# A change to a kernel

A Trainium2 kernel in raw Bass. Each change is traced through the code before it is run; then its result is given, and at the end why.

## The inputs

From the reference program:

~~~python
D_MODEL = 2048
BATCH = 1
SEQ = 256
DEPTH = 1
D_RNN = 2048
RNN_BLOCKS = 16
RNN_BLOCK_W = D_RNN // RNN_BLOCKS
CONV_W = 4
LRU_C = 8.0
HEAD_DIM = 128
HEADS_PER_GROUP = 8
DILATED_GROUPS = ((128, 1), (512, 4), (2048, 16))
N_GROUPS = len(DILATED_GROUPS)
N_ATTN_HEADS = N_GROUPS * HEADS_PER_GROUP
D_QKV = N_ATTN_HEADS * HEAD_DIM
D_ATTN_OUT = HEADS_PER_GROUP * HEAD_DIM
ATTN_BLOCK = 128
ROPE_THETA = 500000.0
ROT_DIM = HEAD_DIM // 4
NORM_EPS = 1e-6
SPLIT_SIZES = (D_RNN, D_RNN, D_QKV, D_QKV, D_QKV, D_ATTN_OUT, D_MODEL, D_MODEL)
D_IN_TOTAL = 2 * D_RNN + 3 * D_QKV + D_ATTN_OUT + 2 * D_MODEL
DEPTH_2 = 2
CTX_LEN = 256
GRID_W = 64
D_MIX = D_MODEL
ATT_WIDTH = D_MIX // 2
POOL_WIDTH = D_MIX // 4
CONV_WIDTH = D_MIX - ATT_WIDTH - POOL_WIDTH
ATT_HEADS = 8
ATT_HD = ATT_WIDTH // (2 * ATT_HEADS)
ATT_VD = 2 * ATT_HD
POOL_WINDOWS = (2, 4, 8, 16)
POOL_GROUPS = len(POOL_WINDOWS)
POOL_GD = POOL_WIDTH // POOL_GROUPS
CONV_K = 31
Q_BLOCK = 128
EPS = 1e-6
def setup_inputs(seed=0):
    out = dict(first_inputs(seed))
    for name, value in second_inputs(seed + 1).items():
        if name != "x":
            out[name + "_2"] = value
    return out
def setup_inputs(seed=0):
    import zlib
    import numpy as np
    out = dict(_drawn_inputs(seed))
    spreads = {}
    factors = {'b_rg': 8.0,
     'b_ig': 8.0,
     'ln_post_g': 3.881,
     'b_mod_2': 4.352,
     'norm_g_2': 5.092,
     'lambda_q1_2': 6.335,
     'lambda_k1_2': 6.06,
     'lambda_q2_2': 7.448,
     'lambda_k2_2': 64.0,
     'subln_g_2': 23.649,
     'pool_scale_2': 8.0,
     'b_dw_2': 34.087,
     'conv_ln_g_2': 32.185,
     'conv_ln_b_2': 64.0}
    for name, (base, spread) in spreads.items():
        noise = np.random.default_rng([zlib.crc32(name.encode()), seed]).standard_normal(out[name].shape)
        drawn = base * np.exp(spread * noise) if base else spread * noise
        out[name] = jnp.asarray(drawn.astype(out[name].dtype))
    for name, factor in factors.items():
        out[name] = (out[name] * factor).astype(out[name].dtype)
    return out
~~~

## The kernel

This version passes the check below. Parts that the changes do not touch are left out, as marked.

~~~python
from contextlib import ExitStack
import math
import concourse.bass as bass
from concourse import mybir
F32 = mybir.dt.float32
F32R = mybir.dt.float32r
ALU = mybir.AluOpType
ACT = mybir.ActivationFunctionType
AX = mybir.AxisListType
ds = bass.ds
P = 128
T = 256
NT = T // P
D = 2048
KT = D // P
CH = 512
EPS = 1e-6
D_RNN = 2048
HG = 8
# ... lines 20 to 24 left out
AG_COL = V_COL + D_QKV
GR_COL = AG_COL + HG * P
GA_COL = GR_COL + D
TAPS1 = 4
SCALE1 = float(P) ** -0.5
LK, SK = 4, 2
NLOAD, NSPLIT = 4, 4
IT1 = 4
# ... lines 33 to 40 stand in the diff
HP = H2 // 2
POOL_W = D // 4
GD = POOL_W // 4
TAPS2 = 31
HALO = TAPS2 // 2
PADW = 16
# ... lines 47 to 54 left out
        self.sem, self.base, self.n = sem, 0, 0
    def link(self, ins):
        ins.then_inc(self.sem, 1)
        self.n += 1
        return self.base + self.n
    def wait(self, eng, value=None):
# ... lines 61 to 63 left out
        self.per = per
# ... lines 65 to 68 left out
def build_program(nc, t, out):
    with ExitStack() as ctx:
        KB = 1024
        base = nc.sbuf_base + (-nc.sbuf_base) % 64
        def at(name, off, shape, dt=F32):
            return nc.alloc_sbuf_tensor_at(name, shape, dt, offset=base + off)
        def sem(name):
            return ctx.enter_context(nc.semaphore(name))
        raw = at("raw", 0, [P, NLOAD, LK, CH])
        w_hi = at("w_hi", 32 * KB, [P, NSPLIT, SK, CH], F32R)
        w_lo = at("w_lo", 48 * KB, [P, NSPLIT, SK, CH], F32R)
# ... lines 80 to 82 left out
        cols_b = at("cols_b", c0 + 1024, [P, P])
# ... lines 84 to 90 left out
        h_hi = at("h_hi", regH, [P, KT, T], F32R)
        h_lo = at("h_lo", regH + 16 * KB, [P, KT, T], F32R)
        u_hi = at("u_hi", regU, [P, KT, T], F32R)
        u_lo = at("u_lo", regU + 16 * KB, [P, KT, T], F32R)
        o_hi = at("o_hi", regO, [P, HG, T], F32R)
        o_lo = at("o_lo", regO + 8 * KB, [P, HG, T], F32R)
        rt = 152 * KB
# ... lines 98 to 110 left out
        sg = at("sg", o3, [P, 4, T])
# ... lines 112 to 119 left out
        m_hi = at("m_hi", rt, [P, KT, T], F32R)
        m_lo = at("m_lo", rt + 16 * KB, [P, KT, T], F32R)
        sig = at("sig", rt + 32 * KB, [P, NT, CH])
        mm = at("mm", rt + 36 * KB, [P, NT, CH])
        mt = at("mt", rt + 40 * KB, [P, NT, CH])
# ... lines 125 to 127 left out
        y_tc = at("y_tc", regU, [P, NT, D])
        x_res = at("x_res", regU + 16 * KB, [P, NT, D])
        g_bc = at("g_bc", regO, [P, D])
        rows_a = at("rows_a", rt + 24 * KB, [P, P])
        rows_b = at("rows_b", rt + 24 * KB + 512, [P, P])
# ... lines 133 to 150 stand in the diff
        stg = at("stg", rt, [P, NT, CH])
        stg2 = at("stg2", rt + 4 * KB, [P, NT, CH])
# ... lines 153 to 178 left out
        gbc = at("gbc", rt + 8 * KB, [P, D])
        ytmp = at("ytmp", rt, [P, NT, CH])
# ... lines 181 to 187 stand in the diff
        LAM, NRM, CV, CCV, BDW, PSC = 0, 16, 48, 64, 80, 88
        raw_ready = [sem(f"raw_ready{i}") for i in range(NLOAD)]
        hi_ready, lo_ready, split_used = (sem(n) for n in ("hi_ready", "lo_ready", "split_used"))
        const_in, x_in, rows_in = sem("const_in"), sem("x_in"), sem("rows_in")
        colsT, cols_ready, sp_ready, spn_ready = sem("colsT"), sem("cols_ready"), sem("sp_ready"), sem("spn_ready")
# ... lines 193 to 196 left out
        roped, qkT_ps, qkT_sb, scores_ps, masked, negmax, probs = (
            sem(n) for n in ("roped", "qkT_ps", "qkT_sb", "scores_ps", "masked", "negmax", "probs"))
        pT_ps, pT_sb, pv_ps, og_ready, oT_ps, oT_hi, oT_lo = (
            sem(n) for n in ("pT_ps", "pT_sb", "pv_ps", "og_ready", "oT_ps", "oT_hi", "oT_lo"))
# ... lines 201 to 203 left out
        gate_read, branch_read, merged, mT_ps, m_hi_r, m_lo_r = (
            sem(n) for n in ("gate_read", "branch_read", "merged", "mT_ps", "m_hi_r", "m_lo_r"))
        y_dve, y_act, out_done = sem("y_dve"), sem("y_act"), sem("out_done")
# ... lines 207 to 212 left out
            def at(self, name, value):
                use = self.use - (name == "roped")
                return self.sems[name], self.totals[name] * use + value
# ... lines 216 to 223 stand in the diff
            xr_in=32, ev_act=STRAIGHT + 2 * HP, ev_dve=STRAIGHT + 2 * HP,
# ... lines 225 to 230 left out
        STREAMS = [("c0", 0, 1, False, True), ("x0", 0, 0, True, True), ("c1", 1, 1, False, False), ("x1", 1, 0, True, True)]
        whole = uses("s", WHOLE, 3)
        ST = [whole[0], whole[1], uses("ctx", dict(xr_in=32, ev_act=4, ev_dve=4, kT_ps=2, kT_sb=4), 1)[0], whole[2]]
        w1 = t["w_in"][0]
        def ktiles(w, lg, cols):
            return w[lg * LK * P:(lg + 1) * LK * P, cols].rearrange("(k p) n -> p k n", p=P)
        def load(sp, lg0, n, first_use, pieces):
            slot = n % NLOAD
            if not first_use:
# ... lines 240 to 250 stand in the diff
            return pieces
        class Turns:
            def __init__(self, start, turn, per):
                assert start % 8 == 0 and per % 8 == 0
                self.sg = start + turn * per
                self.lg = start // 2 + turn * (per // 2)
                self.uses = start // 8 + turn * (per // 8)
        def hi(act, q, n, fresh=False):
            slot = (n // 2) % NLOAD
            if n % 2 == 0:
                act.wait_ge(raw_ready[slot], 32 * (q.uses + n // 8 + 1))
            if not fresh:
                act.wait_ge(split_used, q.sg + (n - NSPLIT + 1))
            act.activation(w_hi[:, n % NSPLIT], raw[:, slot, (n % 2) * SK:(n % 2) * SK + SK],
                           ACT.Copy).then_inc(hi_ready, 1)
        def lo(dve, q, n):
            slot = (n // 2) % NLOAD
            dve.wait_ge(hi_ready, q.sg + (n + 1))
            dve.tensor_tensor(w_lo[:, n % NSPLIT], raw[:, slot, (n % 2) * SK:(n % 2) * SK + SK],
                              w_hi[:, n % NSPLIT].bitcast(F32), ALU.subtract).then_inc(lo_ready, 1)
        def products(pe, q, n, pair, k0, a_hi, a_lo, start, stop):
            pe.wait_ge(lo_ready, q.sg + (n + 1))
            s = n % NSPLIT
            for k in range(SK):
                for m in range(NT):
                    tok = slice(m * P, (m + 1) * P)
                    b, e = start and k == 0, stop and k == SK - 1
                    pe.matmul(acc[pair][m][:, :], a_hi[:, k0 + k, tok], w_hi[:, s, k], start=b, stop=False)
                    pe.matmul(acc[pair][m][:, :], a_hi[:, k0 + k, tok], w_lo[:, s, k], start=False, stop=False)
                    last = pe.matmul(acc[pair][m][:, :], a_lo[:, k0 + k, tok], w_hi[:, s, k], start=False, stop=e)
            last.then_inc(split_used, 1)
        Q1 = lambda turn: Turns(0, turn, SG1)
# ... lines 283 to 299 stand in the diff
        lam_init = [0.8 - 0.6 * math.exp(-0.3 * l) for l in range(LAYERS)]
        block = ctx.enter_context(nc.Block())
        @block.sync
        def _(sp):
# ... lines 304 to 325 left out
            def iteration(it, first):
# ... lines 327 to 332 left out
                for c in range(CH1):
                    for g in range(4):
                        if c in ranges:
                            cols = [ds(b + 256 * it, 256) for b in ranges[c]]
                            pieces = two_ranges(w1, g, cols)
                        else:
                            pieces = halves(w1, g, ds((0 if c == 0 else D_RNN) + CH * it, CH))
                        load(sp, q.lg, 4 * c + g, first and c == 0, pieces)
                    if c == 0:
                        gate_weights(it, first)
# ... lines 343 to 366 stand in the diff
                if not whole:
                    for c in range(4):
                        for g in range(4):
                            load(sp, QA(s).lg, 4 * c + g, False, halves(w, g, slice(K2 + CH * c, K2 + CH * (c + 1))))
                    return
                for c, col in enumerate((AC, BC, UP, GP, GC)):
                    for g in range(4):
                        load(sp, QA(s).lg, 4 * c + g, False, halves(w, g, slice(col, col + CH)))
                with sp.Fori(0, HP) as p:
                    for c, cols in enumerate(((0, K2), (V2, G2))):
                        for g in range(4):
                            load(sp, QP(s, p).lg, 4 * c + g, False, two_ranges(w, g, [ds(b + 256 * p, 256) for b in cols]))
                with sp.Fori(0, NCH // 2) as i2:
# ... lines 380 to 402 stand in the diff
                    pool.wait_ge(y_act, NCH)
                else:
                    pool.wait_ge(*ST[1].at("res", 2 * NCH * NT))
                    pool.wait_ge(*ST[1].at("sink", 32))
                    pool.wait_ge(*ST[1].at("conv", 4))
                pool.dma_start(rows_c[0:TAPS2 * 4, :], t["w_dw_2"][l].rearrange("j (k p) -> (j k) p", p=P)).then_inc(M["wdw_in"], 16)
                for i, name in enumerate(("lambda_q1_2", "lambda_k1_2", "lambda_q2_2", "lambda_k2_2")):
# ... lines 410 to 425 stand in the diff
                    pool.wait_ge(y_dve, NCH + NT)
                    for m in range(NT):
                        pool.dma_start(x_mid[m * P:(m + 1) * P, :], x_res[:, m]).then_inc(x1_out, 16)
                    src = t["ctx_2"][0]
                elif s == 1:
                    pool.wait_ge(x1_out, 32)
                    src = x_mid
                elif s == 2:
                    src = c_mid
# ... lines 435 to 451 left out
                def link(ins):
                    nonlocal n
                    ins.then_inc(S["win"], 1)
                    n += 1
                    pool.wait_ge(*S.at("win", n))
# ... lines 457 to 477 left out
            def ends(s):
# ... lines 479 to 483 left out
                pool.dma_start(lng[:, :], t["conv_ln_g_2"][l:l + 1].to_broadcast([P, CH])).then_inc(S["fin_in"], 16)
                pool.dma_start(lnb[:, :], t["conv_ln_b_2"][l:l + 1].to_broadcast([P, CH])).then_inc(S["fin_in"], 16)
                pool.wait_ge(*S.at("yc_lo", 1))
                src = t["ctx_2"][0] if s == 0 else x_mid
# ... lines 488 to 495 stand in the diff
                    dst = out
                else:
                    pool.wait_ge(*S.at("res", 2 * NCH * NT))
                    dst = c_mid if s == 0 else x_mid
# ... lines 500 to 506 stand in the diff
            ends(0)
            source(1)
# ... lines 509 to 515 stand in the diff
# ... lines 516 to 518 left out
        def _(pe):
# ... lines 520 to 675 left out
            pe.wait_ge(u_lo_r, IT1)
            def t_merged(n):
                pe.wait_ge(merged, 2 * n + 2)
                for j in range(4):
                    for m in range(NT):
# ... lines 681 to 745 stand in the diff
# ... lines 746 to 757 left out
            def stream(s):
# ... lines 759 to 914 left out
                with pe.Fori(0, NCH // 2) as i2:
                    q = QO(s, i2)
                    for half in range(2):
                        if half == 0:
                            pe.wait_ge(*S.at("res", 2 * NT * (2 * i2)))
                        else:
# ... lines 921 to 934 stand in the diff
# ... lines 935 to 938 left out
        def _(act):
# ... lines 940 to 1066 left out
            softmax_exp(last_it)
# ... lines 1068 to 1094 stand in the diff
                act.activation(xr[:, m], y_tc[:, m], ACT.Square, accum_out=small[:, m:m + 1]).then_inc(ss_ready, 1)
            act.wait_ge(ms_ready, 2)
# ... lines 1097 to 1114 stand in the diff
                S = ST[s]
# ... lines 1116 to 1134 left out
            def stream(s):
# ... lines 1136 to 1269 left out
                act.activation(u_hi[:, 12:16, :], ycv[:, :, :], ACT.Copy).then_inc(S["yc_hi"], 1)
                with act.Fori(0, NCH // 2) as i2:
                    for n in range(16):
                        hi(act, QO(s, i2), n)
# ... lines 1274 to 1289 stand in the diff
            stream(3)
            act.wait_ge(*ST[3].at("res", 2 * NCH * NT))
# ... lines 1292 to 1296 left out
        def _(dve):
# ... lines 1298 to 1332 left out
            def seq(ins):
                step.link(ins)
                step.wait(dve)
# ... lines 1336 to 1505 left out
            row_max(last_it)
# ... lines 1507 to 1542 stand in the diff
                step.link(dve.scalar_tensor_tensor(out=y_tc[:, m], in0=y_tc[:, m], scalar=small[:, 6 + m:7 + m],
                                                   in1=g_bc[:, :], op0=ALU.mult, op1=ALU.mult))
            step.wait(dve)
            for m in range(NT):
# ... lines 1547 to 1572 stand in the diff
                dve.tensor_reduce(sm[:, 0:2], lamv[:, 0:4:2], AX.X, ALU.add).then_inc(M["lam_p"], 1)
                dve.wait_ge(*M.at("lam_e", 1))
                seq(dve.tensor_tensor(sm[:, 4:5], sm[:, 3:4], sm[:, 2:3], ALU.subtract))
                seq(dve.tensor_scalar(sm[:, 4:5], sm[:, 4:5], lam_init[l], None, ALU.subtract))
# ... lines 1577 to 1585 stand in the diff
                for n in range(32):
                    lo(dve, q, n)
                    if n in (11, 19):
                        c = n // 8 - 1
                        dve.wait_ge(split_used, STR_SG[s] + 8 * (c + 1))
# ... lines 1591 to 1598 left out
            def stream(s):
# ... lines 1600 to 1651 left out
                    dve.tensor_tensor(u_lo[:, k, :], pair_of(X[2]), u_hi[:, k, :].bitcast(F32), ALU.subtract).then_inc(S["o_lo"], 1)
# ... lines 1653 to 1805 left out
                def residual(n, half):
# ... lines 1807 to 1809 left out
                        dve.tensor_tensor(ytmp[:, m], acc[half][m][:, :], gbc[:, c], ALU.mult).then_inc(S["res"], 1)
                    dve.wait_ge(*S.at("res", 2 * NT * n + NT))
                    for m in range(NT):
                        dve.tensor_tensor(xo[:, m, c], xo[:, m, c], ytmp[:, m], ALU.add).then_inc(S["res"], 1)
                with dve.Fori(0, NCH // 2) as i2:
                    for n in range(16):
                        lo(dve, QO(s, i2), n)
# ... lines 1817 to 1828 stand in the diff
            stream(3)
# ... lines 1830 to 1835 left out
def constants():
# ... lines 1837 to 1854 left out
    tok = np.arange(T)
# ... lines 1856 to 1862 stand in the diff
    return {"axial_table": axial, "mod_select": select, "window_reciprocals": recip, "identity": np.eye(P, dtype=np.float32), "rope_table": rope, "dilated_masks": masks}
# ... lines 1864 to 1881 left out
~~~

## The check

Each version is built for the chip and then run in the instruction-level simulator with its race detector on. The run must end, and the outputs must be finite and agree with the reference within bounds. A version can fail by a data race, a semaphore race, a deadlock, NaN or inf, wrong values, a read of memory that it has not written, or a refusal by the build. The simulator fills memory that was never written with NaN and refuses most reads of bytes that still belong to an earlier tile.

## Change 1, to the kernel above

~~~diff
--- before.py
+++ after.py
@@ -33,8 +33,21 @@
 CH1 = 7
 SG1 = CH1 * KT // SK
 LG1 = SG1 // 2
-SG2 = 28
 NCH = D // CH
+BIG2, MODS2 = 28, 48
+SG2 = BIG2 + MODS2
+SELW = 40
+MCH = 12
+ORDER2 = []
+for _g in range(SG2 // 2):
+    _big = [k * (SG2 // 2 - 1) // (BIG2 // 2) for k in range(BIG2 // 2)]
+    _n = sum(p < _g for p in _big)
+    ORDER2 += [(_g in _big, 2 * (_n if _g in _big else _g - _n) + j) for j in range(2)]
+BODY2 = [(big, i + half * (0 if big else MODS2)) for half in range(2) for big, i in ORDER2]
+def big_at(half, i):
+    return half * SG2 + ORDER2.index((True, i))
+def mod_at(c):
+    return BODY2.index((False, 8 * c + 7))
 LAYERS = 2
 ATT = D // 2
 H2 = 8
@@ -133,18 +146,18 @@
         cm = c0 + 1792
         wdw = at("wdw", cm, [P, TAPS2 * 4])
         rope2 = at("rope2", cm + 512, [P, 2, NT, 32])
-        modcol = at("modcol", cm + 1024, [P, 3 * KT, 2])
-        acol = at("acol", cm + 1408, [P, KT])
-        sel = at("sel", cm + 1472, [P, 2])
-        smod = at("smod", cm + 1536, [P, KT, 4], F32R)
-        scs = at("scs", cm + 1792, [P, 2 * KT])
-        lamv = at("lamv", cm + 1920, [P, 4, 64])
-        subln2 = at("subln2", cm + 2944, [P, 2, P])
-        sm = at("sm", cm + 3968, [P, 64])
-        bns = at("bns", cm + 4224, [P, NT, 6])
-        rows_c = at("rows_c", rt + 50 * KB, [P, P])
-        modchunk = at("modchunk", rt + 32 * KB, [P, 2, CH])
-        mrow = at("mrow", rt + 36 * KB, [P, 2, CH])
+        modcol = at("modcol", cm + 1024, [P, LAYERS * 2 * KT, 2])
+        acol = at("acol", cm + 1536, [P, KT])
+        sel = at("sel", cm + 4416, [P, SELW])
+        smod = at("smod", cm + 1664, [P, KT, 4], F32R)
+        scs = at("scs", cm + 1920, [P, 2 * KT])
+        lamv = at("lamv", cm + 2048, [P, 4, 64])
+        subln2 = at("subln2", cm + 3072, [P, 2, P])
+        sm = at("sm", cm + 4096, [P, 64])
+        bns = at("bns", cm + 4352, [P, NT, 6])
+        rows_c = at("rows_c", rt + 52 * KB, [P, P])
+        modchunk = at("modchunk", rt + 44 * KB, [P, 2, CH])
+        mrow = at("mrow", rt + 48 * KB, [P, 2, CH])
         kc = at("kc", regO, [P, H2, T])
         vc = at("vc", regO + 8 * KB, [P, NT, H2 * P])
         H = KB // 2
@@ -181,7 +194,7 @@
         fbc = at("fbc", regO, [P, D])
         x_mid = nc.dram_tensor("x_mid", (T, D), F32, kind="Internal").ap()
         c_mid = nc.dram_tensor("c_mid", (T, D), F32, kind="Internal").ap()
-        m_mid = nc.dram_tensor("m_mid", (2, 3 * D), F32, kind="Internal").ap()
+        m_mid = nc.dram_tensor("m_mid", (LAYERS, 2, D), F32, kind="Internal").ap()
         acc = [[ctx.enter_context(nc.psum_tensor(f"acc{a}{b}", [P, CH], F32)) for b in range(NT)] for a in range(2)]
         X = [ctx.enter_context(nc.psum_tensor(f"aux{a}", [P, CH], F32)) for a in range(4)]
         LNPRE, CONVW, CONVB, BRG, BIG = 0, 16, 80, 96, 112
@@ -216,8 +229,10 @@
         def uses(prefix, totals, count):
             sems = {n: sem(f"{prefix}_{n}") for n in totals}
             return [Signals(sems, totals, i) for i in range(count)]
-        MOD = uses("mod", dict(bias_in0=16 * 6, bias_in1=16 * 6, chunk=12, cols_ps=12, rows_ps=12, cols=12, rows=12, rows_out0=16 * 6, rows_out1=16 * 6,
-                               wdw_in=16, wdw_ps=1, small_in=96, lam_p=1, lam_e=1), LAYERS)
+        mod_chunk, mod_sel, mod_read = sem("mod_chunk"), sem("mod_sel"), sem("mod_read")
+        bias_in = [sem(f"bias_in{i}") for i in range(2)]
+        gate_out = [sem(f"gate_out{i}") for i in range(2)]
+        MOD = uses("mod", dict(wdw_in=16, wdw_ps=1, small_in=96, lam_p=1, lam_e=1), LAYERS)
         cv_sig, smod_r = sem("cv_sig"), sem("smod_r")
         cm_in, x1_out, res1_in, final_in = sem("cm_in"), sem("x1_out"), sem("res1_in"), sem("final_in")
         WHOLE = dict(
@@ -240,11 +255,10 @@
                 sp.wait_ge(lo_ready, 2 * (lg0 + n - NLOAD) + 2)
             for dst, src in pieces(slot):
                 sp.dma_start(dst, src).then_inc(raw_ready[slot], 16)
+        def whole_rows(src):
+            return lambda slot: [(raw[:, slot, 2 * j:2 * j + 2, :], src[:, 2 * j:2 * j + 2, :]) for j in (1, 0)]
         def halves(w, lg, cols):
-            def pieces(slot):
-                src = ktiles(w, lg, cols)
-                return [(raw[:, slot, 2 * j:2 * j + 2, :], src[:, 2 * j:2 * j + 2, :]) for j in (1, 0)]
-            return pieces
+            return whole_rows(ktiles(w, lg, cols))
         def two_ranges(w, lg, cols):
             def pieces(slot):
                 return [(raw[:, slot, :, 256 * j:256 * (j + 1)], ktiles(w, lg, cols[j])) for j in range(2)]
@@ -283,17 +297,14 @@
         S2 = IT1 * SG1
         Q2 = lambda turn: Turns(S2, turn, 2 * SG2)
         S3 = S2 + NCH * SG2
-        Q3 = lambda turn: Turns(S3, turn, 8)
+        Q3 = Turns(S3, 0, 8)
         at_sg = S3 + NCH * 8
-        MOD_SG, STR_SG = [], []
+        STR_SG = []
         for k in range(LAYERS):
-            MOD_SG.append(at_sg)
-            at_sg += 12 * 8
             for whole in (True, True) if k == 0 else (False, True):
                 STR_SG.append(at_sg)
                 at_sg += (STRAIGHT * 8 + HP * SGP + NCH * 8) if whole else 4 * 8
         END_SG = at_sg
-        QM = lambda l, i2: Turns(MOD_SG[l], i2, 16)
         QA = lambda s: Turns(STR_SG[s], 0, 8)
         QP = lambda s, p: Turns(STR_SG[s] + STRAIGHT * 8, p, SGP)
         QO = lambda s, i2: Turns(STR_SG[s] + STRAIGHT * 8 + HP * SGP, i2, 16)
@@ -343,24 +354,22 @@
             iteration(0, True)
             with sp.Fori(1, IT1) as it:
                 iteration(it, False)
-            def out_chunk(q, half, n):
-                for i, (w, count, col) in enumerate(((w1, 4, GR_COL), (t["w_rnn_out"][0], 4, 0),
-                                                     (w1, 4, GA_COL), (t["w_attn_out"][0], 2, 0))):
-                    at0 = (0, 4, 8, 12)[i]
-                    for g in range(count):
-                        load(sp, q.lg, 14 * half + at0 + g, False, halves(w, g, ds(col + CH * n, CH)))
             with sp.Fori(0, NCH // 2) as i2:
-                for half in range(2):
-                    out_chunk(Q2(i2), half, 2 * i2 + half)
-            with sp.Fori(0, NCH) as n:
+                for g in range(SG2):
+                    big, i = BODY2[2 * g]
+                    if big:
+                        k = i // 2
+                        w, col = ((w1, GR_COL), (t["w_rnn_out"][0], 0), (w1, GA_COL), (t["w_attn_out"][0], 0))[k // 4]
+                        n = 2 * i2 + 2 * g // SG2
+                        pieces = halves(w, k % 4, ds(col + CH * n, CH))
+                    else:
+                        c, k = i // 8, i // 2 % 4
+                        rows = t["w_mod_2"][ds(i2, 1), LK * P * k:LK * P * (k + 1), CH * c:CH * (c + 1)]
+                        pieces = whole_rows(rows.rearrange("l (k p) n -> p (l k) n", p=P))
+                    load(sp, Q2(i2).lg, g, False, pieces)
+            for n in range(NCH):
                 for g in range(4):
-                    load(sp, Q3(n).lg, g, False, halves(t["w_o"][0], g, ds(CH * n, CH)))
-            def modulation(l):
-                w = t["w_mod_2"][l]
-                with sp.Fori(0, 6) as i2:
-                    for half in range(2):
-                        for g in range(4):
-                            load(sp, QM(l, i2).lg, 4 * half + g, False, halves(w, g, ds(CH * (2 * i2 + half), CH)))
+                    load(sp, Q3.lg, 4 * n + g, False, halves(t["w_o"][0], g, slice(CH * n, CH * (n + 1))))
             def stream(s):
                 _, l, kind, _, whole = STREAMS[s]
                 w = t["w_in_2"][l]
@@ -380,23 +389,32 @@
                     for half in range(2):
                         for g in range(4):
                             load(sp, QO(s, i2).lg, 4 * half + g, False, halves(t["w_out_2"][l], g, ds(CH * (2 * i2 + half), CH)))
-            modulation(0)
-            stream(0)
-            stream(1)
-            modulation(1)
-            stream(2)
-            stream(3)
+            for s in range(len(STREAMS)):
+                stream(s)
         @block.gpsimd
         def _(pool):
             pool.wait_ge(xn_ready, 2)
             pool.memset(rx[:, :, 0:PAD], 0.0).then_inc(pad_ready, 1)
+            pool.wait_ge(oT_lo, IT1)
+            pool.dma_start(rope2[:, :, :, :], t["axial_table"]).then_inc(cm_in, 16)
+            pool.dma_start(sel[0:5, :], t["mod_select"]).then_inc(cm_in, 16)
+            with pool.Fori(0, LAYERS) as l:
+                def gate_rows(c):
+                    pool.wait_ge(mod_read, MCH * l + c + 1)
+                    pool.dma_start(m_mid[ds(l, 1), :, CH * (c - 8):CH * (c - 7)].rearrange("l v n -> (l v) n"),
+                                   mrow[0:2, c % 2, :]).then_inc(gate_out[c % 2], 16)
+                for c in range(MCH):
+                    pool.wait_ge(mod_sel, MCH * l + max(c - 1, 0))
+                    pool.dma_start(modchunk[4:5, c % 2, :], t["b_mod_2"][ds(l, 1), CH * c:CH * (c + 1)]).then_inc(bias_in[c % 2], 16)
+                    if c >= 10:
+                        gate_rows(c - 2)
+                gate_rows(10)
+                gate_rows(11)
             pool.wait_ge(split_used, S3)
             pool.dma_start(g_bc[:, :], t["ln_post_g"].to_broadcast([P, D])).then_inc(res1_in, 16)
             for m in range(NT):
                 pool.dma_start(x_res[:, m], t["x"][0][m * P:(m + 1) * P, :]).then_inc(res1_in, 16)
-            pool.dma_start(rope2[:, :, :, :], t["axial_table"]).then_inc(cm_in, 16)
-            pool.dma_start(sel[0:5, :], t["mod_select"]).then_inc(cm_in, 16)
-            def modulation(l):
+            def layer_vectors(l):
                 M = MOD[l]
                 if l == 0:
                     pool.wait_ge(y_dve, NCH)
@@ -410,16 +428,6 @@
                     pool.dma_start(lamv[:, i], t[name][l:l + 1].to_broadcast([P, 64])).then_inc(M["small_in"], 16)
                 for i in range(2):
                     pool.dma_start(subln2[:, i], t["subln_g_2"][l:l + 1].to_broadcast([P, P])).then_inc(M["small_in"], 16)
-                for n in range(12):
-                    if n >= 2:
-                        pool.wait_ge(*M.at("rows_ps", n - 1))
-                    pool.dma_start(modchunk[4:5, n % 2, :], t["b_mod_2"][l:l + 1, CH * n:CH * (n + 1)]).then_inc(M[f"bias_in{n % 2}"], 16)
-                    if n >= 2:
-                        pool.wait_ge(*M.at("rows", n - 1))
-                        pool.dma_start(m_mid[:, CH * (n - 2):CH * (n - 1)], mrow[0:2, n % 2, :]).then_inc(M[f"rows_out{n % 2}"], 16)
-                for n in (12, 13):
-                    pool.wait_ge(*M.at("rows", n - 1))
-                    pool.dma_start(m_mid[:, CH * (n - 2):CH * (n - 1)], mrow[0:2, n % 2, :]).then_inc(M[f"rows_out{n % 2}"], 16)
             def source(s):
                 S = ST[s]
                 if s == 0:
@@ -488,8 +496,8 @@
                 for m in range(NT):
                     pool.dma_start(xo[:, m], src[m * P:(m + 1) * P, :]).then_inc(S["res_in"], 16)
                 for i in range(2):
-                    pool.wait_ge(*MOD[l].at(f"rows_out{i}", 16 * 6))
-                pool.dma_start(gbc[:, :], m_mid[kind:kind + 1, 2 * D:3 * D].to_broadcast([P, D])).then_inc(S["res_in"], 16)
+                    pool.wait_ge(gate_out[i], 16 * 2 * LAYERS)
+                pool.dma_start(gbc[:, :], m_mid[l, kind:kind + 1, :].to_broadcast([P, D])).then_inc(S["res_in"], 16)
                 if s == 3:
                     pool.dma_start(fbc[:, :], t["final_g_2"].rearrange("(a n) -> a n", a=1).to_broadcast([P, D])).then_inc(final_in, 16)
                     pool.wait_ge(*S.at("res", 2 * NCH * NT + 2))
@@ -500,7 +508,7 @@
                 for m in range(NT):
                     pool.dma_start(dst[m * P:(m + 1) * P, :], xo[:, m]).then_inc(S["sink"], 16)
                 pool.wait_ge(*S.at("sink", 32))
-            modulation(0)
+            layer_vectors(0)
             source(0)
             windows(0)
             pairs(0)
@@ -509,7 +517,7 @@
             windows(1)
             pairs(1)
             ends(1)
-            modulation(1)
+            layer_vectors(1)
             source(2)
             source(3)
             windows(3)
@@ -681,65 +689,75 @@
                         last = pe.transpose(X[j // 2][:, (2 * (j % 2) + m) * P:(2 * (j % 2) + m + 1) * P],
                                             mm[:, m, j * P:(j + 1) * P], ident[:, :])
                 last.then_inc(mT_ps, 1)
+            def mod_products(i2, q, n, i):
+                c, g, s = i // 8, i % 8, n % NSPLIT
+                if g == 0:
+                    pe.wait_ge(mod_chunk, MCH * i2 + max(c - 1, 0))
+                pe.wait_ge(lo_ready, q.sg + (n + 1))
+                for k in range(SK):
+                    a, x = smod[:, 2 * g + k, :], X[2 + c % 2][0:4, :]
+                    pe.matmul(x, a, w_hi[:, s, k], start=g == 0 and k == 0, stop=False)
+                    last = pe.matmul(x, a, w_lo[:, s, k], start=False, stop=g == 7 and k == 1)
+                last.then_inc(split_used, 1)
+            def mod_sums(i2, c, merged_before):
+                pe.wait_ge(mod_chunk, MCH * i2 + c + 1)
+                pe.wait_ge(bias_in[c % 2], 16 * (MCH // 2 * i2 + c // 2 + 1))
+                pe.wait_ge(mod_read, MCH * i2 + c)
+                pe.wait_ge(m_lo_r, 2 * (2 * i2 + merged_before))
+                if c < 8:
+                    for j in range(4):
+                        last = pe.matmul(X[0][:, 2 * j:2 * j + 2], modchunk[0:5, c % 2, j * P:(j + 1) * P], sel[0:5, 0:2],
+                                         start=True, stop=True)
+                else:
+                    last = pe.matmul(X[0][0:SELW, :], sel[0:5, :], modchunk[0:5, c % 2, :], start=True, stop=True)
+                last.then_inc(mod_sel, 1)
+            pe.wait_ge(smod_r, 1)
+            pe.wait_ge(cm_in, 32)
+            SUMS, TM = 6, 5
             with pe.Fori(0, NCH // 2) as i2:
-                for half in range(2):
-                    q = Q2(i2)
-                    chunk = 2 * i2 + half
-                    n = SG2 * half
-                    for i, (a, b, count) in enumerate(((h_hi, h_lo, 8), (u_hi, u_lo, 8), (h_hi, h_lo, 8), (o_hi, o_lo, 4))):
-                        pe.wait_ge((gate_read, branch_read)[i % 2], 2 * chunk + i // 2)
-                        for g in range(count):
-                            products(pe, q, n, i % 2, 2 * g, a, b, g == 0, g == count - 1)
-                            n += 1
-                    pe.wait_ge(m_lo_r, 2 * chunk)
-                    t_merged(chunk)
+                q = Q2(i2)
+                def sides(n):
+                    for half in range(2):
+                        if n == big_at(half, BIG2 - 1) + TM:
+                            pe.wait_ge(mod_read, MCH * i2 + sum(mod_at(c) + SUMS < n for c in range(MCH)))
+                            pe.wait_ge(m_lo_r, 2 * (2 * i2 + half))
+                            t_merged(2 * i2 + half)
+                    for c in range(MCH):
+                        if n == mod_at(c) + SUMS:
+                            mod_sums(i2, c, sum(big_at(h, BIG2 - 1) + TM <= n for h in range(2)))
+                for n, (big, i) in enumerate(BODY2):
+                    sides(n)
+                    if not big:
+                        mod_products(i2, q, n, i)
+                        continue
+                    part, g = i // 8, i % 8
+                    a, b = ((h_hi, h_lo), (u_hi, u_lo), (h_hi, h_lo), (o_hi, o_lo))[part]
+                    if g == 0:
+                        pe.wait_ge((gate_read, branch_read)[part % 2], 2 * (2 * i2 + n // SG2) + part // 2)
+                    products(pe, q, n, part % 2, 2 * g, a, b, g == 0, i in (7, 15, 23, 27))
+                for n in range(2 * SG2, 2 * SG2 + 16):
+                    sides(n)
             pe.wait_ge(m_lo_r, 2 * NCH)
-            with pe.Fori(0, NCH) as n:
-                q = Q3(n)
-                pe.wait_ge(y_dve, n)
-                pe.wait_ge(y_act, n)
+            for n in range(NCH):
+                if n >= 2:
+                    pe.wait_ge(y_dve, n - 1)
+                    pe.wait_ge(y_act, n - 1)
                 for g in range(8):
-                    products(pe, q, g, 0, 2 * g, m_hi, m_lo, g == 0, g == 7)
+                    products(pe, Q3, 8 * n + g, n % 2, 2 * g, m_hi, m_lo, g == 0, g == 7)
             def eight(x0, src, of):
                 for j in range(4):
                     for m in range(NT):
                         last = pe.transpose(X[x0 + j // 2][:, (2 * (j % 2) + m) * P:(2 * (j % 2) + m + 1) * P],
                                             src[:, m, j * P:(j + 1) * P], ident[:, :])
                 return last
-            def modulation(l):
+            def layer_vectors(l):
                 M = MOD[l]
                 pe.wait_ge(*M.at("wdw_in", 16))
-                if l == 0:
-                    pe.wait_ge(m_lo_r, 2 * NCH)
-                    pe.wait_ge(cm_in, 32)
-                    pe.wait_ge(y_dve, NCH)
-                    pe.wait_ge(y_act, NCH)
-                    pe.wait_ge(smod_r, 1)
-                else:
-                    pe.wait_ge(*ST[1].at("res", 2 * NCH * NT))
+                pe.wait_ge(m_lo_r, 2 * NCH) if l == 0 else pe.wait_ge(*ST[1].at("res", 2 * NCH * NT))
+                pe.wait_ge(mod_read, MCH * LAYERS)
+                pe.wait_ge(y_dve, NCH)
+                pe.wait_ge(y_act, NCH)
                 pe.transpose(X[3][:, 0:TAPS2 * 4], rows_c[0:TAPS2 * 4, :], ident[0:TAPS2 * 4, 0:TAPS2 * 4]).then_inc(M["wdw_ps"], 1)
-                with pe.Fori(0, 6) as i2:
-                    q = QM(l, i2)
-                    for half in range(2):
-                        n = 2 * i2 + half
-                        for g in range(8):
-                            sgn = 8 * half + g
-                            pe.wait_ge(lo_ready, q.sg + (sgn + 1))
-                            s = sgn % NSPLIT
-                            for k in range(SK):
-                                a = smod[:, 2 * g + k, :]
-                                pe.matmul(acc[half][0][0:4, :], a, w_hi[:, s, k], start=g == 0 and k == 0, stop=False)
-                                last = pe.matmul(acc[half][0][0:4, :], a, w_lo[:, s, k], start=False, stop=g == 7 and k == 1)
-                            last.then_inc(split_used, 1)
-                        pe.wait_ge(*M.at("chunk", n + 1))
-                        pe.wait_ge(*M.at(f"bias_in{half}", 16 * (i2 + 1)))
-                        pe.wait_ge(*M.at("cols", n))
-                        pe.wait_ge(*M.at("rows", n))
-                        for j in range(4):
-                            last = pe.matmul(X[0][:, 2 * j:2 * j + 2], modchunk[0:5, half, j * P:(j + 1) * P], sel[0:5, :],
-                                             start=True, stop=True)
-                        last.then_inc(M["cols_ps"], 1)
-                        pe.matmul(X[1][0:2, :], sel[0:5, :], modchunk[0:5, half, :], start=True, stop=True).then_inc(M["rows_ps"], 1)
             def context_keys(s):
                 S = ST[s]
                 q = QA(s)
@@ -921,14 +939,14 @@
                             pe.wait_ge(*S.at("res", 2 * NT * (2 * i2)))
                         for g in range(8):
                             products(pe, q, 8 * half + g, half, 2 * g, u_hi, u_lo, g == 0, g == 7)
-            modulation(0)
+            layer_vectors(0)
             norm_transposes(8)
             pe.wait_ge(nlo, 16)
             stream(0)
             norm_transposes(16)
             pe.wait_ge(nlo, 24)
             stream(1)
-            modulation(1)
+            layer_vectors(1)
             norm_transposes(24)
             pe.wait_ge(nlo, 32)
             context_keys(2)
@@ -1068,27 +1086,43 @@
             pT_copy(last_it, 0)
             pT_copy(last_it, 1)
             oT_copy(last_it)
+            act.wait_ge(masked, 6 * IT1)
+            act.activation(scs[:, :], cols_b[:, CV:CV + 2 * KT], ACT.Sigmoid).then_inc(cv_sig, 1)
             with act.Fori(0, NCH // 2) as i2:
-                for half in range(2):
-                    chunk = 2 * i2 + half
-                    for n in range(SG2 * half, SG2 * half + SG2):
-                        hi(act, Q2(i2), n)
-                        r = n - SG2 * half
-                        if r in (9, 25):
-                            i = (r - 9) // 16
-                            act.wait_ge(split_used, S2 + SG2 * chunk + 16 * i + 8)
-                            act.wait_ge(branch_read, 2 * chunk + i)
-                            act.activation(sig[:, 0], acc[0][0][:, :], ACT.Sigmoid)
-                            act.activation(sig[:, 1], acc[0][1][:, :], ACT.Sigmoid).then_inc(gate_read, 1)
-                    for j in range(2):
-                        act.wait_ge(mT_ps, chunk + 1)
-                        act.activation(m_hi[:, ds(4 * chunk + 2 * j, 2), :], X[j][:, :].rearrange("p (a c) -> p a c", a=2),
-                                       ACT.Copy).then_inc(m_hi_r, 1)
-            with act.Fori(0, NCH) as n:
-                for g in range(8):
-                    hi(act, Q3(n), g)
-                act.wait_ge(split_used, S3 + 8 * n + 8)
-                act.activation(y_tc[:, 1, ds(CH * n, CH)], acc[0][1][:, :], ACT.Copy).then_inc(y_act, 1)
+                q = Q2(i2)
+                def sides(n):
+                    for half in range(2):
+                        chunk = 2 * i2 + half
+                        for i in range(2):
+                            end = big_at(half, 16 * i + 7)
+                            if n == end + 2:
+                                act.wait_ge(split_used, q.sg + (end + 1))
+                                act.wait_ge(branch_read, 2 * chunk + i)
+                                act.activation(sig[:, 0], acc[0][0][:, :], ACT.Sigmoid)
+                                act.activation(sig[:, 1], acc[0][1][:, :], ACT.Sigmoid).then_inc(gate_read, 1)
+                        if n == big_at(half, BIG2 - 1) + 8:
+                            for j in range(2):
+                                act.wait_ge(mT_ps, chunk + 1)
+                                act.activation(m_hi[:, ds(4 * chunk + 2 * j, 2), :], X[j][:, :].rearrange("p (a c) -> p a c", a=2),
+                                               ACT.Copy).then_inc(m_hi_r, 1)
+                    for c in range(8, MCH):
+                        if n == mod_at(c) + 9:
+                            act.wait_ge(mod_sel, MCH * i2 + c + 1)
+                            act.wait_ge(gate_out[c % 2], 16 * (2 * i2 + (c - 8) // 2))
+                            act.activation(mrow[0:2, c % 2, :], X[0][0:2, :], ACT.Copy).then_inc(mod_read, 1)
+                for n in range(2 * SG2):
+                    hi(act, q, n)
+                    sides(n)
+                for n in range(2 * SG2, 2 * SG2 + 16):
+                    sides(n)
+            for n in range(8 * NCH):
+                hi(act, Q3, n)
+                if n >= 8 and n % 8 == 2:
+                    c = n // 8 - 1
+                    act.wait_ge(split_used, S3 + 8 * c + 8)
+                    act.activation(y_tc[:, 1, CH * c:CH * (c + 1)], acc[c % 2][1][:, :], ACT.Copy).then_inc(y_act, 1)
+            act.wait_ge(split_used, S3 + 8 * NCH)
+            act.activation(y_tc[:, 1, CH * (NCH - 1):], acc[1][1][:, :], ACT.Copy).then_inc(y_act, 1)
             act.wait_ge(y_dve, NCH)
             act.wait_ge(y_act, NCH)
             for m in range(NT):
@@ -1097,18 +1131,8 @@
             act.activation(small[:, 4:6], small[:, 2:4], ACT.Sqrt).then_inc(sd_ready, 1)
             def pair_of(x, v):
                 return x[:, :].rearrange("p (a c) -> p a c", a=2)
-            def modulation(l):
+            def layer_vectors(l):
                 M = MOD[l]
-                if l == 0:
-                    act.activation(scs[:, :], cols_b[:, CV:CV + 2 * KT], ACT.Sigmoid).then_inc(cv_sig, 1)
-                with act.Fori(0, 6) as i2:
-                    for half in range(2):
-                        n = 2 * i2 + half
-                        for g in range(8):
-                            hi(act, QM(l, i2), 8 * half + g)
-                        act.wait_ge(*M.at("rows_ps", n + 1))
-                        act.wait_ge(*M.at(f"rows_out{half}", 16 * i2))
-                        act.activation(mrow[0:2, half, :], X[1][0:2, :], ACT.Copy).then_inc(M["rows"], 1)
                 act.wait_ge(*M.at("lam_p", 1))
                 act.activation(sm[:, 2:4], sm[:, 0:2], ACT.Exp).then_inc(M["lam_e"], 1)
             def context_keys(s):
@@ -1274,16 +1298,16 @@
             def normal(s):
                 norm_stats(s + 2, *ST[s].at("xr_in", 32))
                 norm_hi(s + 1)
-            modulation(0)
+            layer_vectors(0)
             act.wait_ge(y_dve, NCH + NT)
-            act.wait_ge(split_used, MOD_SG[0])
+            act.wait_ge(split_used, STR_SG[0])
             normal(0)
             stream(0)
             act.wait_ge(split_used, STR_SG[1])
             normal(1)
             stream(1)
-            modulation(1)
-            act.wait_ge(split_used, MOD_SG[1])
+            layer_vectors(1)
+            act.wait_ge(split_used, STR_SG[2])
             normal(2)
             context_keys(2)
             normal(3)
@@ -1507,36 +1531,62 @@
             gate_o(last_it, 0)
             gate_o(last_it, 1)
             o_low(last_it)
+            dve.wait_ge(cv_sig, 1)
+            seq(dve.tensor_tensor(scs[:, :], scs[:, :], cols_b[:, CV:CV + 2 * KT], ALU.mult))
+            sv = scs[:, :].rearrange("p (v k) -> p k v", v=2)
+            seq(dve.tensor_copy(smod[:, :, 0:2], sv))
+            dve.tensor_tensor(smod[:, :, 2:4], sv, smod[:, :, 0:2].bitcast(F32), ALU.subtract).then_inc(smod_r, 1)
             with dve.Fori(0, NCH // 2) as i2:
                 step.enter(i2, 2 * 2)
-                for half in range(2):
-                    chunk = 2 * i2 + half
-                    for n in range(SG2 * half, SG2 * half + SG2):
-                        lo(dve, Q2(i2), n)
-                        if n - SG2 * half == 18:
-                            dve.wait_ge(split_used, S2 + SG2 * chunk + 16)
+                q = Q2(i2)
+                def sides(n):
+                    for half in range(2):
+                        chunk = 2 * i2 + half
+                        end = big_at(half, 15)
+                        if n == end + 3:
+                            dve.wait_ge(split_used, q.sg + (end + 1))
                             dve.wait_ge(gate_read, 2 * chunk + 1)
                             dve.wait_ge(mT_ps, chunk)
                             step.link(dve.tensor_tensor(mm[:, 0], sig[:, 0], acc[1][0][:, :], ALU.mult))
                             dve.tensor_tensor(mm[:, 1], sig[:, 1], acc[1][1][:, :], ALU.mult).then_inc(branch_read, 1)
-                    dve.wait_ge(split_used, S2 + SG2 * chunk + 28)
-                    dve.wait_ge(gate_read, 2 * chunk + 2)
-                    step.link(dve.tensor_tensor(mt[:, 0], sig[:, 0], acc[1][0][:, :], ALU.mult))
-                    dve.tensor_tensor(mt[:, 1], sig[:, 1], acc[1][1][:, :], ALU.mult).then_inc(branch_read, 1)
-                    dve.wait_ge(branch_read, 2 * chunk + 2)
-                    for m in range(NT):
-                        dve.tensor_tensor(mm[:, m], mm[:, m], mt[:, m], ALU.add).then_inc(merged, 1)
-                    for j in range(2):
-                        dve.wait_ge(m_hi_r, 2 * chunk + j + 1)
-                        k = ds(4 * chunk + 2 * j, 2)
-                        dve.tensor_tensor(m_lo[:, k, :], X[j][:, :].rearrange("p (a c) -> p a c", a=2),
-                                          m_hi[:, k, :].bitcast(F32), ALU.subtract).then_inc(m_lo_r, 1)
+                        end = big_at(half, BIG2 - 1)
+                        if n == end + 3:
+                            dve.wait_ge(split_used, q.sg + (end + 1))
+                            dve.wait_ge(gate_read, 2 * chunk + 2)
+                            step.link(dve.tensor_tensor(mt[:, 0], sig[:, 0], acc[1][0][:, :], ALU.mult))
+                            dve.tensor_tensor(mt[:, 1], sig[:, 1], acc[1][1][:, :], ALU.mult).then_inc(branch_read, 1)
+                            dve.wait_ge(branch_read, 2 * chunk + 2)
+                            for m in range(NT):
+                                dve.tensor_tensor(mm[:, m], mm[:, m], mt[:, m], ALU.add).then_inc(merged, 1)
+                        if n == end + 9:
+                            for j in range(2):
+                                dve.wait_ge(m_hi_r, 2 * chunk + j + 1)
+                                k = ds(4 * chunk + 2 * j, 2)
+                                dve.tensor_tensor(m_lo[:, k, :], X[j][:, :].rearrange("p (a c) -> p a c", a=2),
+                                                  m_hi[:, k, :].bitcast(F32), ALU.subtract).then_inc(m_lo_r, 1)
+                    for c in range(MCH):
+                        if n == mod_at(c) + 3:
+                            dve.wait_ge(split_used, q.sg + (mod_at(c) + 1))
+                            dve.wait_ge(mod_sel, MCH * i2 + max(c - 1, 0))
+                            dve.tensor_copy(modchunk[0:4, c % 2, :], X[2 + c % 2][0:4, :]).then_inc(mod_chunk, 1)
+                        if c < 8 and n == mod_at(c) + 9:
+                            dve.wait_ge(mod_sel, MCH * i2 + c + 1)
+                            dve.tensor_copy(modcol[:, ds(2 * KT * i2 + 4 * c, 4), :],
+                                            X[0][:, 0:8].rearrange("p (a c) -> p a c", a=4)).then_inc(mod_read, 1)
+                for n in range(2 * SG2):
+                    lo(dve, q, n)
+                    sides(n)
+                for n in range(2 * SG2, 2 * SG2 + 16):
+                    sides(n)
             step.leave(NCH // 2)
-            with dve.Fori(0, NCH) as n:
-                for g in range(8):
-                    lo(dve, Q3(n), g)
-                dve.wait_ge(split_used, S3 + 8 * n + 8)
-                dve.tensor_copy(y_tc[:, 0, ds(CH * n, CH)], acc[0][0][:, :]).then_inc(y_dve, 1)
+            for n in range(8 * NCH):
+                lo(dve, Q3, n)
+                if n >= 8 and n % 8 == 2:
+                    c = n // 8 - 1
+                    dve.wait_ge(split_used, S3 + 8 * c + 8)
+                    dve.tensor_copy(y_tc[:, 0, CH * c:CH * (c + 1)], acc[c % 2][0][:, :]).then_inc(y_dve, 1)
+            dve.wait_ge(split_used, S3 + 8 * NCH)
+            dve.tensor_copy(y_tc[:, 0, CH * (NCH - 1):], acc[1][0][:, :]).then_inc(y_dve, 1)
             rstd_of(1)
             dve.wait_ge(res1_in, 48)
             for m in range(NT):
@@ -1547,26 +1597,10 @@
                 dve.tensor_tensor(x_res[:, m], x_res[:, m], y_tc[:, m], ALU.add).then_inc(y_dve, 1)
             def pair_of(x):
                 return x[:, :].rearrange("p (a c) -> p a c", a=2)
-            def modulation(l):
+            def layer_vectors(l):
                 M = MOD[l]
-                if l == 0:
-                    dve.wait_ge(cv_sig, 1)
-                    seq(dve.tensor_tensor(scs[:, :], scs[:, :], cols_b[:, CV:CV + 2 * KT], ALU.mult))
-                    sv = scs[:, :].rearrange("p (v k) -> p k v", v=2)
-                    seq(dve.tensor_copy(smod[:, :, 0:2], sv))
-                    dve.tensor_tensor(smod[:, :, 2:4], sv, smod[:, :, 0:2].bitcast(F32), ALU.subtract).then_inc(smod_r, 1)
                 dve.wait_ge(*M.at("wdw_ps", 1))
                 seq(dve.tensor_copy(wdw[:, :], X[3][:, 0:TAPS2 * 4]))
-                with dve.Fori(0, 6) as i2:
-                    for half in range(2):
-                        n = 2 * i2 + half
-                        for g in range(8):
-                            lo(dve, QM(l, i2), 8 * half + g)
-                        dve.wait_ge(split_used, MOD_SG[l] + 8 * n + 8)
-                        dve.wait_ge(*M.at("rows_ps", n))
-                        dve.tensor_copy(modchunk[0:4, half, :], acc[half][0][0:4, :]).then_inc(M["chunk"], 1)
-                        dve.wait_ge(*M.at("cols_ps", n + 1))
-                        dve.tensor_copy(modcol[:, ds(8 * i2 + 4 * half, 4), :], X[0][:, 0:8].rearrange("p (a c) -> p a c", a=4)).then_inc(M["cols"], 1)
                 dve.wait_ge(*M.at("small_in", 96))
                 lv = lamv[:, :, :].rearrange("p (a b) c -> p a b c", a=2)
                 seq(dve.tensor_tensor(lamv[:, 0:4:2], lv[:, :, 0], lv[:, :, 1], ALU.mult))
@@ -1577,9 +1611,9 @@
                 seq(dve.tensor_scalar(subln2[:, :, :], subln2[:, :, :], 1.0 - lam_init[l], None, ALU.mult))
             def normal(s):
                 _, l, kind, _, _ = STREAMS[s]
-                seq(dve.scalar_tensor_tensor(out=acol[:, :], in0=modcol[:, KT:2 * KT, kind], scalar=1.0,
+                seq(dve.scalar_tensor_tensor(out=acol[:, :], in0=modcol[:, (2 * l + 1) * KT:(2 * l + 2) * KT, kind], scalar=1.0,
                                              in1=cols_b[:, NRM + KT * l:NRM + KT * (l + 1)], op0=ALU.add, op1=ALU.mult))
-                norm(s + 1, s + 2, lambda ct: acol[:, ct:ct + 1], lambda ct: modcol[:, ct, kind:kind + 1])
+                norm(s + 1, s + 2, lambda ct: acol[:, ct:ct + 1], lambda ct: modcol[:, 2 * KT * l + ct, kind:kind + 1])
             def context_keys(s):
                 S = ST[s]
                 q = QA(s)
@@ -1817,12 +1851,12 @@
                         if n % 8 == 7:
                             dve.wait_ge(*S.at("res_in", 48))
                             residual(2 * i2 + n // 8, n // 8)
-            modulation(0)
+            layer_vectors(0)
             normal(0)
             stream(0)
             normal(1)
             stream(1)
-            modulation(1)
+            layer_vectors(1)
             normal(2)
             context_keys(2)
             normal(3)
@@ -1856,7 +1890,8 @@
     ang2 = np.stack([(p.astype(np.float32)[:, None] * inv2[None, :]).astype(np.float32) for p in (tok // 64, tok % 64)], 1)
     axial = np.stack([np.cos(ang2), np.sin(ang2)]).astype(np.float32)
     axial = np.ascontiguousarray(axial.reshape(2, NT, P, 32).transpose(2, 0, 1, 3))
-    select = np.array([[1, 0], [0, 1], [1, 0], [0, 1], [1, 1]], np.float32)
+    select = np.zeros((5, SELW), np.float32)
+    select[:, 0:2] = [[1, 0], [0, 1], [1, 0], [0, 1], [1, 1]]
     half = np.array([1, 2, 4, 8])[:, None]
     count = np.minimum(tok[None, :] + half, T) - np.maximum(tok[None, :] - half, 0)
     recip = (np.float32(1.0) / count.astype(np.float32)).astype(np.float32)[None]
~~~

### Trace

1. The diff in order.
- Constants: `SG2` 28→76, `ORDER2`, `BODY2`, `SELW=40`, `MCH=12`.
- SBUF: `modcol` doubles; `acol` to `bns` shift; `sel` goes to cm+4416; `rows_c`, `modchunk`, `mrow` go to rt+52, 44, 48 KB. DRAM `m_mid` becomes (2,2,2048).
- Semaphores: `mod_chunk`, `mod_sel`, `mod_read`, `bias_in`, `gate_out` replace `MOD` entries.
- Queues: SP mixes w_mod_2 loads into phase 2; pool loads bias rows and stores gates there; PE uses X[2]/X[3] for modulation products and X[0] for sums; ACT and DVE get `sides(n)`.
- The `w_o` loop is unrolled over two `acc` pairs; `modulation` shrinks to `layer_vectors`; `mod_select` becomes (5,40).

2. Byte layout relative to cm: modcol 1024+512=1536; acol to 1600; smod 1664+256=1920; scs to 2048; lamv to 3072; subln2 to 4096; sm to 4352; bns to 4400; sel 4416+160=4576. These are disjoint. The old end was 4272, so growth is 304 B; the following neighbour is in left-out lines. Phase 2 in rt: m_hi 0–16, m_lo 16–32, sig 32–36, mm 36–40, mt 40–44, modchunk 44–48, mrow 48–52, rows_c from 52 KB. No overlap.

3. Schedule. `_big` = k·37//14 = 0,2,5,7,10,13,15,18,21,23,26,29,31,34: 14 distinct pairs, leaving 24 modulation pairs, 48 steps. Twice gives 96 = 12 chunks of 8. `big_at(0,·)` for 7,15,23,27: 15, 37, 59, 69; half 1 adds 76. `mod_at(c)`: 13, 25, 39, 51, 65, 75, 89, 101, 115, 127, 141, 151. One trip handles layer i2, and NCH//2 = 2 = LAYERS.

4. Ring arithmetic. Per trip there are 152 steps and 76 loads, 19 per raw slot, and `Turns` gives 152//8=19 uses. 152 is divisible by 4, so w slots stay aligned. S2=224, S3=528, both multiples of 8. `Q3` with n to 31 and lg+4n+g agree. Modulation load k = i//2%4 brings blocks 4k to 4k+3, and `smod[:, 2*g + k, :]` uses blocks 0 to 15 in that order.

5. Do X[2]/X[3] get overwritten early? Chunk c at g==0 waits `mod_chunk >= 12*i2 + c-1`, so chunk c-2 has been copied. Chunk 2 starts at n=28; DVE copies chunk 0 at 16. On trip 1, c=0 waits 12, met by the DVE copy in the tail at 154, which needs only product 151. Attention readers before the loop: `smod_r` follows the DVE's `o_low(last_it)` and `cv_sig`, which follows ACT's `oT_copy(last_it)`. Closed.

6. X[0] is shared by sums and merges. PE sums at mod_at+6: 19, 31, …, 71, 81, …, 147, 157; merges at 74 and 150. Merge at 74 waits mod_read 12*i2+5; DVE reads c=4 at n=74, after lo(74), which needs product 70 only, and sum 4 ran before product 71. No cycle. Sum 5 at 81 waits m_lo_r 2, set by DVE at 78, after ACT's m_hi at 77. Merge at 150 waits mod_read 11: ACT reads c=10 at 150, hi(150) needing product 146. Sum 11 at 157 waits m_lo_r 4, DVE 154. All tails run to 167, beyond 160, so none is dropped.

7. Could `mod_read`, incremented by DVE (c<8) and ACT (c≥8), be met by the wrong increment? Each increment follows `mod_sel` c+1, and each sum waits mod_read ≥ 12*i2+c first. The chain is strictly serial, across trips too.

8. modchunk and pool. Bias c waits mod_sel 12l+c-1, so sum c-2 has finished reading; DVE has the same wait. `bias_in` per parity counts 16*(6*i2+c//2+1), and the next one of that parity is issued only after the earlier was consumed, which avoids the Trainium skill's DMA-page hazard of two DMAs sharing a count. Could pool and ACT lock? ACT c=10 waits `gate_out[0]` 16*(2*i2+1), from gate_rows(8), issued after mod_sel 9 and mod_read 9, ACT's step 124. That ordering has no loop. `ends` waits 64 = four stores per parity.

9. Gate pipeline. ACT at 17 and 61, DVE at 40 and 72; PE part 2 starts at 42, part 3 at 62, half 1 part 0 at 76 and part 1 at 96. Each wait value refers to work already placed earlier. `step.link` runs four times, matching `step.enter(i2, 2 * 2)`. Enter's handling of the two prior `seq` calls is left out.

10. Operands. `X[0][0:SELW, :]` is 40 partitions by 512 fp32, one bank; sel[0:5] is written by DMA before `cm_in` 32. Later columns are zero, and ACT reads rows 0–1. Sums use `start=True`, which clears bits in X[0] alone; no accumulation is open there. The view `"l (k p) n -> p (l k) n"` groups a size-one l; whether the builder accepts its unequal stride cannot be seen. `m_mid[ds(l,1)]` merges contiguously.

11. Modulation consumers. Columns 32*i2+4c: shift 0–15, scale 16–31 of each layer; `normal` reads (2l+1)*KT and 2*KT*l+ct. Gate columns CH*(c-8) match `m_mid[l, kind:kind+1, :]`. DVE's own modcol writes are ordered through mod_read, PE's sums and later split_used waits.

12. The `w_o` loop. n=0 uses acc[0] after m_lo_r 8, which follows all gate reads. n=2 waits y_dve, y_act ≥1, produced at step 10. The last copy reads acc[1], 3%2=1. y_tc overlays u only after split S3+8.

13. Removed waits. Earlier, PE's modulation waits on DVE's chunks also ordered DVE's `wdw` copy from X[3] before PE reused X[3]. Does `norm_transposes(8)` now overtake it? DVE's copy is a `seq`, completed before `normal(0)`; per-token scaling must precede the transposes and needs DVE's rstd after it, though those lines are left out. X[3] before the transpose is free: PE waited mod_chunk and mod_read 24.

14. The last two gate stores read mrow (rt+48–52 KB) with no completion wait until `ends(0)`. A stream-0 writer at those bytes would race unless something else orders it after the stores; the stream layout is left out, so no fault is shown. Likewise `oT_lo` reaching 4 only at the end, and `masked` reaching 24, rest on left-out lines consistent with one `o_low` per iteration.

15. No printed line yields a fault. The riskiest new access is X[0], shared by sums and merges; it is closed by `pe.wait_ge(mod_read, MCH * i2 + sum(...))` and the m_lo_r wait in `mod_sums`. The remaining exposure is unseen aliasing of mrow. The forecast is a pass.

Verdict before the run: it passes the check (chance of passing: 76 in 100).

### Result

The version passed the check.

## Why change 1 passed

A near version failed with a data race:

~~~text
RaceCondition: Single-core race (core 0)
WRITE(rows_c_107) without proper synchronization with prior op READ(mrow_109) that updates gate_out1 to 64, but this WRITE only waited on gate_out1 >= 48. Both are SDMA packets (numbered per (queue, engine) ring, over the whole run, in the order their producers registered them): prior is packets on SWDGE queue 0 (qPoolDynamic) engines 0,1 (#33 on engine 0); current is packets on SWDGE queue 0 (qPoolDynamic) engines 0,1,2,3,4,5,6,7,8,9,10,11,12,13,14,15 (#37 on engine 0): the two DMAs spray these bytes over their engines differently (or the simulator does not know which engine moves which byte  [cut]
[cut]
~~~

From that version to this one (the hunks that bear on the fault; 4 others are left out):

~~~diff
--- before.py
+++ after.py
@@ -155,5 +156,5 @@
         sm = at("sm", cm + 4096, [P, 64])
         bns = at("bns", cm + 4352, [P, NT, 6])
-        rows_c = at("rows_c", rt + 50 * KB, [P, P])
+        rows_c = at("rows_c", rt + 52 * KB, [P, P])
         modchunk = at("modchunk", rt + 44 * KB, [P, 2, CH])
         mrow = at("mrow", rt + 48 * KB, [P, 2, CH])
~~~

The place closest to breaking was the staging of gate rows. `mrow` is [P, 2, CH] fp32, 4 KB, at rt+48 KB, so it fills rt+48 to rt+52 KB. Pool issues the last two stores, `gate_rows(10)` and `gate_rows(11)`, with no wait for their completion, then in `layer_vectors(0)` loads `rows_c[0:TAPS2 * 4, :]`.

In the near version `rows_c` stood at `rt + 50 * KB`, where `mrow[:, 1]` begins, so its 512 B lay inside that 2 KB row. The message names that pair: the write of `rows_c` against the read of `mrow` whose completion brings `gate_out1` to 64, while only 48 was waited for. The 48 matches ACT's trip-1 wait for c=11, `16 * (2 * i2 + (c - 8) // 2)` = 16*3; the final store, the fourth of odd parity, had no waiter before the load.

Now `rows_c = at("rows_c", rt + 52 * KB, [P, P])` starts where `mrow` ends, so the two share no byte. The order is still absent; disjoint addresses make it unnecessary. The rule is this: within one ring, that is one queue of one DMA engine, a later packet's write comes after an earlier packet's read, but nothing is ordered across engines. The message puts the store on engines 0 and 1 and the load on engines 0 to 15 of the same queue, so the ring does not order the two; a wait for the store's full completion count would order the load after it. Four other hunks between the two versions are not printed, and the near run's message says nothing of what they do.

On a chip. No chip run of this version is shown, and a pass in the simulator leaves that open.

The trace in hindsight. The forecast was right. Step 2 decided it: "mrow 48–52, rows_c from 52 KB. No overlap" is exactly the separation the near version lacked, though the trace did not connect it with the unfinished stores of step 14. Step 14 saw that those stores have no completion wait until `ends(0)` and left later writers at rt+48–52 KB open; the pass settles that for the checker. Step 15 named `X[0]` as riskiest, while the near failure was in `mrow`.

False: step 1 says that `modcol` doubles; it grows from `3 * KT` to `LAYERS * 2 * KT` pairs, 384 to 512 B per partition, and step 2 counts the 512 B correctly. Step 13 holds: PE's wait in `layer_vectors` is `mod_read` 24, and `mod_chunk` 24 is waited earlier, in `mod_sums`.

Steps 2, 9, 10, 13 and 14 rested partly on left-out lines.

To carry over. When a change moves DMA staging rows into a shared scratch region, compare their byte range with every buffer the same queue loads next, because a later DMA's writes on that queue follow an earlier store's reads only within one engine's ring, and where the two spread over the engines differently the ring does not order them, while a wait on the store's full completion count does.
